# A change to a kernel

A Trainium2 kernel in Tile for eight cores. Each change is traced through the code before it is run; then its result is given, and at the end why.

## The inputs

From the reference program:

~~~python
D_MODEL = 2048
BATCH = 1
SEQ = 256
DEPTH = 1
HEAD_DIM = 64
A_HEADS = 16
A_KV_HEADS = 4
A_WINDOW = 128
A_BLOCK = 128
B_HEADS = 8
B_BLOCK = 256
B_TOPK = 3
B_QCHUNK = 32
C_HEADS = 8
C_LATENT = 128
IDX_HEADS = 8
IDX_DIM = 32
C_TOPK_MAX = 256
C_QCHUNK = 128
REL_BUCKETS = 32
REL_MAX_DIST = 2048
N_ATTN_HEADS = A_HEADS + B_HEADS + C_HEADS
PEER_HEADS = 8
PEER_KEYS = 128
PEER_N = PEER_KEYS * PEER_KEYS
PEER_QDIM = 256
PEER_TOPK = 16
PEER_TCHUNK = 128
EPS = 1e-6
NEG = -1e30
IN_SPLITS = (A_HEADS * HEAD_DIM, A_KV_HEADS * HEAD_DIM, A_KV_HEADS * HEAD_DIM,
             B_HEADS * HEAD_DIM, B_HEADS * HEAD_DIM, B_HEADS * HEAD_DIM,
             C_HEADS * HEAD_DIM, C_LATENT, IDX_HEADS * IDX_DIM, IDX_DIM, IDX_HEADS,
             D_MODEL, D_MODEL, D_MODEL)
IN_COLS = sum(IN_SPLITS)
kernel_name = "hybrid_gated_swa_moba_dsa_peer"
_drawn_inputs = setup_float32
def setup_float32(seed: int = 0) -> dict:
    key = jax.random.key(0)
    ks = jax.random.split(key, 18)
    def nrm(k, shape, scale):
        return jax.random.normal(k, shape, jnp.float32) * scale
    L = DEPTH
    return {
        "x": nrm(ks[0], (BATCH, SEQ, D_MODEL), 1.0),
        "rel_bias": nrm(ks[1], (REL_BUCKETS, N_ATTN_HEADS), 0.5),
        "g_mix": 1.0 + nrm(ks[2], (L, D_MODEL), 0.02),
        "w_in": nrm(ks[3], (L, D_MODEL, IN_COLS), D_MODEL ** -0.5),
        "a_sinks": nrm(ks[4], (L, A_HEADS), 0.5),
        "c_lat_gain": 1.0 + nrm(ks[5], (L, C_LATENT), 0.02),
        "c_w_uk": nrm(ks[6], (L, C_LATENT, C_HEADS, HEAD_DIM), C_LATENT ** -0.5),
        "c_w_uv": nrm(ks[7], (L, C_LATENT, C_HEADS, HEAD_DIM), C_LATENT ** -0.5),
        "w_br_a": nrm(ks[8], (L, A_HEADS * HEAD_DIM, D_MODEL), (A_HEADS * HEAD_DIM) ** -0.5),
        "w_br_b": nrm(ks[9], (L, B_HEADS * HEAD_DIM, D_MODEL), (B_HEADS * HEAD_DIM) ** -0.5),
        "w_br_c": nrm(ks[10], (L, C_HEADS * HEAD_DIM, D_MODEL), (C_HEADS * HEAD_DIM) ** -0.5),
        "w_out": nrm(ks[11], (L, D_MODEL, D_MODEL), D_MODEL ** -0.5),
        "g_ffn": 1.0 + nrm(ks[12], (L, D_MODEL), 0.02),
        "peer_w_q": nrm(ks[13], (L, D_MODEL, PEER_HEADS * PEER_QDIM), D_MODEL ** -0.5),
        "peer_sub_keys": nrm(ks[14], (L, PEER_HEADS, 2, PEER_KEYS, PEER_QDIM // 2), (PEER_QDIM // 2) ** -0.5),
        "peer_u": nrm(ks[15], (L, PEER_N, D_MODEL), D_MODEL ** -0.5),
        "peer_v": nrm(ks[16], (L, PEER_N, D_MODEL), 0.25),
        "g_final": 1.0 + nrm(ks[17], (D_MODEL,), 0.02),
    }
def setup_float32(seed=0):
    import zlib
    import numpy as np
    out = dict(_drawn_inputs(seed))
    spreads = {}
    factors = {'a_sinks': 23.462, 'c_lat_gain': 5.347, 'g_ffn': 10.319, 'g_final': 7.969}
    for name, (base, spread) in spreads.items():
        noise = np.random.default_rng([zlib.crc32(name.encode()), seed]).standard_normal(out[name].shape)
        drawn = base * np.exp(spread * noise) if base else spread * noise
        out[name] = __import__('jax').numpy.asarray(drawn.astype(out[name].dtype))
    for name, factor in factors.items():
        out[name] = (out[name] * factor).astype(out[name].dtype)
    return out
def setup_inputs():
    return {k: jnp.asarray(v).astype(jnp.bfloat16) for k, v in setup_float32(0).items()}
~~~

## The kernel

This version passes the check below. Parts that the changes do not touch are left out, as marked.

~~~python
import math
import numpy as np
import ml_dtypes
from concourse import bass, mybir
BF = mybir.dt.bfloat16
F32 = mybir.dt.float32
U32 = mybir.dt.uint32
ALU = mybir.AluOpType
AF = mybir.ActivationFunctionType
AX = mybir.AxisListType
ALLC = ("core_a", "core_b", "hbm")
GRP = [list(range(8))]
NEG = -1e30
EPS = 1e-6
def input_shard_spec():
    return {
        "a_sinks": (None, ALLC),
        "c_w_uk": (None, None, ALLC, None),
        "c_w_uv": (None, None, ALLC, None),
        "w_br_a": (None, None, ALLC),
        "w_br_b": (None, None, ALLC),
        "w_br_c": (None, None, ALLC),
# ... lines 23 to 30 left out
def _bucket(d):
    if d < 16:
        return max(d, 0)
    large = 16 + int(np.float32(np.log(np.float32(d) / np.float32(16))) / np.float32(math.log(128.0)) * np.float32(16))
    return min(large, 31)
def _const_tables():
# ... lines 37 to 41 left out
    for u in range(512):
        d = 255 - u
        if d >= 0:
            cb[_bucket(d), 384 + u] = 1.0
        else:
            cb[32, 384 + u] = NEG
        if d >= 128:
# ... lines 49 to 63 left out
    io = np.repeat(np.arange(128), 32)[None, :].astype(bf)
    return cb.astype(bf), cf, eye, caus, lanes, io
def kernel(tc, ins, outs):
    nc = tc.nc
# ... lines 68 to 75 left out
    val_d = nc.dram_tensor("toep_val", [4, 512], BF, kind="Internal")
    def exchange(items):
        with tc.collective(replica_groups=GRP, shared_outs=[o for o, *_ in items], sems=1) as cc:
            (recv,) = cc.sems
            n = 0
            for o, i, kind, pat in items:
                n += cc.remote_dma_broadcast_einops(o, i, remote_sem=recv, **{kind: pat})
            cc.wait_inc(recv, n, acquire=[o for o, *_ in items])
    P0 = tc.sbuf_pool(name="p0", bufs=1)
    p0 = P0.__enter__()
    psc = tc.psum_pool(name="ps", bufs=1)
    ps = psc.__enter__()
    def ptr(nm="tr"):
        return ps.tile([128, 1024], BF, name=nm, tag="tr", bufs=2)
    def pmm(nm="mm"):
        return ps.tile([128, 512], F32, name=nm, tag="mm", bufs=3)
    def psm(nm="sm"):
        return ps.tile([128, 512], F32, name=nm, tag="sm", bufs=3)
    P1 = tc.sbuf_pool(name="p1", bufs=1)
    p1 = P1.__enter__()
    ET = mybir.EngineType
    MAN1 = tc.manual_schedule(engines={ET.PE, ET.DVE, ET.Activation, ET.SP})
    MAN1.__enter__()
    DEP = mybir.DependencyInfo(mybir.DependencyClass.Sync, mybir.DependencyReason.DATA)
    flight = []
    gate = [None]
    def ld(dst, src, depth=4):
        i = nc.sync.dma_start(out=dst, in_=src)
        if len(flight) >= depth:
            tc.add_manual_dep(i.ins, flight[-depth].ins.name, DEP, reason="pace")
        if gate[0] is not None:
            tc.add_manual_dep(i.ins, gate[0].ins.name, DEP, reason="gate")
            gate[0] = None
        flight.append(i)
    def after(i):
        gate[0] = i
    x = p1.tile([128, 2, 2048], BF, name="x", tag="x")
    xv = ins["x"].rearrange("b (a p) d -> p (b a) d", p=128)
    cb = p0.tile([128, 1408], BF, name="cb")
    gv = p0.tile([18, 128], BF, name="gv")
# ... lines 116 to 119 left out
    nc.scalar.dma_start(out=gv[16:18, :], in_=ins["g_ffn"].rearrange("l (k p) -> (l k) p", p=128))
    spid = nc.sync.partition_id()
    identb, antib, twoI = cb[:, 0:128], cb[:, 128:256], cb[:, 256:384]
    oh = cb[0:33, 384:896]
    cf = p0.tile([128, 256], F32, name="cf")
    selsum, hmask, iota16, identf = cf[:, 0:32], cf[:, 32:48], cf[:, 48:64], cf[:, 128:256]
    win = ins["w_in"].rearrange("l (k p) c -> p (l k) c", p=128)
    kcol = spid // 2 * 64
    def wcols(dst, width, col):
        ld(dst, win[:, :, bass.ds(col, width)])
    widx = p1.tile([128, 16, 53], BF, name="widx", tag="widx")
    wcols(widx[:], 53, spid * 53 + 3584)
    relo = p0.tile([33, 4], BF, name="relo")
    nc.vector.memset(relo[32:33, :], 1.0)
    rb = ins["rel_bias"]
    ld(relo[0:32, 0:2], rb[:, bass.ds(spid * 2, 2)])
    ld(relo[0:32, 2:3], rb[:, bass.ds(spid + 16, 1)])
    ld(relo[0:32, 3:4], rb[:, bass.ds(spid + 24, 1)])
    ld(cb[0:33, 384:1408], cb_d[0:33, 384:1408])
    ld(cf[:], cf_d[:, :])
    w3 = p1.tile([128, 16, 128], BF, name="wqbqc", tag="wqbqc")
    wcols(w3[:, :, 0:64], 64, spid * 64 + 1536)
    wcols(w3[:, :, 64:128], 64, spid * 64 + 3072)
    ld(cb[:, 128:384], cb_d[:, 128:384])
    w1 = p1.tile([128, 16, 128], BF, name="wqa", tag="wqa")
    wcols(w1[:], 128, spid * 128)
    w2 = p1.tile([128, 16, 128], BF, name="wka", tag="wka")
    wcols(w2[:, :, 0:64], 64, kcol + 1024)
    sel = p0.tile([128, 2, 32], F32, name="sel")
    ld(sel[:], eye_d[:, :].rearrange("(a p) c -> p a c", p=128)[:, :, bass.ds(spid * 32, 32)])
    cmask = p0.tile([32, 256], F32, name="cmask")
    ld(cmask[:], caus_d[bass.ds(spid * 32, 32), :])
    uv = ins["peer_u"].rearrange("l (i j) d -> j (l i) d", j=128)
    vv = ins["peer_v"].rearrange("l (i j) d -> j (l i) d", j=128)
    epsr = p0.tile([128, 2], F32, name="nhalf")
    nc.vector.memset(epsr[:], -0.5)
    onesf = p0.tile([128, 128], F32, name="onesf")
    nc.vector.memset(onesf[:], 1.0)
    zero = p1.tile([128, 512], BF, name="zero", tag="th2")
    nc.vector.memset(zero[:], 0.0)
    wg = [p1.tile([128, 16, 256], BF, name="wg%d" % ty, tag="wg", bufs=2) for ty in range(2)]
    xo = p1.tile([128, 2, 256], BF, name="xo")
    wbra = p1.tile([128, 8, 256], BF, name="wbra")
    wbrbc = p1.tile([128, 8, 256], BF, name="wbrbc")
    wq = p0.tile([128, 16, 256], BF, name="wq")
    UT = [p0.tile([128, 8, 16, 128], BF, name="UT%d" % b, tag="uv%d" % b) for b in range(2)]
    uns = {}
    def uload(i):
        uns[i] = p0.tile([128, 2048], BF, name="un", tag="un", bufs=3)
        ld(uns[i][:], uv[:, i, :])
    def u_steps(i, engs="VA"):
        for hf in range(2):
            pt = ptr("put")
            for k8 in range(8):
                k = hf * 8 + k8
                nc.tensor.transpose(pt[:, k8 * 128:k8 * 128 + 128], uns[i][:, k * 128:k * 128 + 128], identb)
                if k8 % 2:
                    yield
            dst = UT[i // 8][:, i % 8, hf * 8:hf * 8 + 8, :].rearrange("p a b -> p (a b)")
            if engs[hf] == "V":
                nc.vector.tensor_copy(dst, pt[:])
            else:
                nc.scalar.activation(dst, pt[:], AF.Copy)
    def utrans(i, engs="VA"):
        for _ in u_steps(i, engs):
            pass
    def rsqrt_mean(dst, src, n, w):
        tmp = p0.tile([128, w], F32, name="rstmp")
        nc.vector.tensor_scalar(tmp[:], src, 1.0 / n, EPS, op0=ALU.mult, op1=ALU.add)
        nc.gpsimd.tensor_tensor(dst, tmp[:], epsr[:, 0:w], ALU.pow)
    def row_broadcast(src, nm):
        dg = p0.tile([128, 2, 128], F32, name="dg" + nm)
        for a in range(2):
            nc.vector.tensor_scalar(dg[:, a, :], identf, src[:, a:a + 1], None, op0=ALU.mult)
        pb = psm("pb" + nm)
        nc.tensor.matmul(pb[:, 0:256], lhsT=onesf[:], rhs=dg[:].rearrange("p a c -> p (a c)"), start=True, stop=True)
        rbc = p0.tile([128, 256], F32, name="rbc" + nm)
        nc.scalar.activation(rbc[:], pb[:, 0:256], AF.Copy)
        return rbc
    fillq = []
    def fill(n):
        while n > 0 and fillq:
            if next(fillq[0], 0) == 0:
                fillq.pop(0)
            else:
                n -= 1
    def fill_all():
        fill(10 ** 9)
    warm = psm("warm")
    for _ in range(11):
        nc.tensor.matmul(warm[:], lhsT=zero[:, 0:128], rhs=zero[:], start=True, stop=True)
    junk = p1.tile([128, 2, 2, 1024], BF, name="junk", tag="wout")
    ssx = p0.tile([128, 2, 2], F32, name="ssx")
    def stats(hf):
        x0, x1 = x[:, 0, hf * 1024:hf * 1024 + 1024], x[:, 1, hf * 1024:hf * 1024 + 1024]
        nc.scalar.activation(junk[:, 0, hf, :], x0, AF.Square, accum_out=ssx[:, 0, hf:hf + 1])
        nc.vector.scalar_tensor_tensor(junk[:, 1, hf, :], x1, 1.0, x1, op0=ALU.mult, op1=ALU.mult, accum_out=ssx[:, 1, hf:hf + 1])
    stats(0)
    pg = ptr("pgv")
    nc.tensor.transpose(pg[:, 0:18], gv[:], identb[0:18, 0:18])
    gT = p0.tile([128, 18], F32, name="gT")
    nc.vector.tensor_copy(gT[:], pg[:, 0:18])
    stats(1)
    zsc = p0.tile([128, 2], F32, name="zsc")
    xh = p1.tile([128, 16, 256], BF, name="xh")
    xl = p1.tile([128, 16, 256], BF, name="xl", tag="xl")
    pix = [psm("pix%d" % a) for a in range(2)]
    pj3 = pmm("pj3")
    def xt(q):
        pt = ptr("pxt")
        for k4 in range(4):
            for a in range(2):
                nc.tensor.transpose(pt[:, k4 * 256 + a * 128:k4 * 256 + a * 128 + 128], x[:, a, (4 * q + k4) * 128:(4 * q + k4 + 1) * 128], identb)
        for k4 in range(4):
            k = 4 * q + k4
            src = pt[:, k4 * 256:k4 * 256 + 256]
            nc.scalar.activation(xh[:, k, :], src, AF.Copy, scale=gT[:, k:k + 1])
            nc.vector.scalar_tensor_tensor(xl[:, k, :], src, gT[:, k:k + 1], xh[:, k, :], op0=ALU.mult, op1=ALU.subtract)
    def pixq(q):
        for k in range(4 * q, 4 * q + 4):
            for a in range(2):
                for half, src in enumerate((xh, xl)):
                    nc.tensor.matmul(pix[a][:, 0:53], lhsT=src[:, k, a * 128:(a + 1) * 128], rhs=widx[:, k, :],
                                     start=half == 0 and k == 0, stop=half == 1 and k == 15)
    def pj3q(q):
        for k in range(4 * q, 4 * q + 4):
            nc.tensor.matmul(pj3[:, 0:256], lhsT=w3[:, k, :], rhs=xh[:, k, :], start=k == 0, stop=k == 15)
    xt(0)
    xt(1)
    pv = psm("pval")
    nc.tensor.matmul(pv[0:4, 0:512], lhsT=relo[0:33, :], rhs=oh, start=True, stop=True)
    xt(2)
    ss1 = p0.tile([128, 2], F32, name="ss1")
    nc.vector.tensor_tensor(ss1[:], ssx[:, :, 0], ssx[:, :, 1], ALU.add)
    r = p0.tile([128, 2], F32, name="r")
    rsqrt_mean(r[:], ss1[:], 2048, 2)
    pixq(0)
    pj3q(0)
    xt(3)
    vsb = p1.tile([4, 512], BF, name="vsb")
    pixq(1)
    pj3q(1)
    pixq(2)
    pj3q(2)
    pixq(3)
    ixs = p1.tile([128, 2, 53], F32, name="ixs")
    for a in range(2):
        li = nc.vector.tensor_scalar(ixs[:, a, :], pix[a][:, 0:53], r[:, a:a + 1], None, op0=ALU.mult)
    idx = p1.tile([128, 2, 8, 53], F32, name="idx", tag="idx")
    nc.vector.tensor_copy(vsb[:], pv[0:4, 0:512])
    nc.vector.memset(vsb[0:2, 0:128], NEG)
    exchange([(idx[:], ixs[:], "repeat", "R p a f -> S p a R f")])
    idxv = idx[:].rearrange("p a r f -> p a (r f)")
    va = val_d[:, :]
    toep = p1.tile([128, 4, 256], BF, name="toep", tag="widx")
    ld(val_d[:, :], vsb[:])
    after(li)
    w4 = p1.tile([128, 16, 64], BF, name="wkb", tag="wkb")
    wcols(w4[:], 64, spid * 64 + 2048)
    w5 = p1.tile([128, 16, 128], BF, name="wvv", tag="wvv")
    wcols(w5[:, :, 0:64], 64, kcol + 1280)
    ld(toep[:], bass.AP(tensor=va.tensor, offset=va.offset, ap=[[1, 128], [512, 4], [1, 256]]))
    wcols(w5[:, :, 64:128], 64, spid * 64 + 2560)
    cgain = p0.tile([128, 128], BF, name="cgain")
    ld(cgain[:], ins["c_lat_gain"][:, :].to_broadcast([128, 128]))
    wuk2 = p0.tile([128, 2, 64], BF, name="wuk2")
    ukv = ins["c_w_uk"].rearrange("l c h d -> c (l h) d")
    ld(wuk2[:, 0:1, :], ukv)
    ld(wuk2[:, 1:2, :], ukv)
    snk = p0.tile([128, 2], BF, name="snk")
    ld(snk[:], ins["a_sinks"][:, :].to_broadcast([128, 2]))
    wuv = p0.tile([128, 1, 64], BF, name="wuv")
    ld(wuv[:], ins["c_w_uv"].rearrange("l c h d -> c (l h) d"))
    wcols(wg[0][:], 256, spid * 256 + 4008)
    wcols(wg[1][:], 256, spid * 256 + 6056)
    skn = p0.tile([128, 2, 128], BF, name="skn")
    ld(skn[:], ins["peer_sub_keys"].rearrange("l h a k d -> k (l h a) d"))
    iotaI = p0.tile([128, 16], F32, name="iotaI")
    ld(iotaI[:], lanes_d[0:1, bass.ds(spid * 16, 16)].to_broadcast([128, 16]))
    gfin = p0.tile([128, 256], BF, name="gfin")
    ld(gfin[:], ins["g_final"][:].unsqueeze(0).to_broadcast([128, 256]))
    pj3q(3)
    rbc = row_broadcast(r, "1")
    nc.vector.tensor_scalar(zsc[:], gT[:, 16:18], 0.5, None, op0=ALU.mult)
    sel4 = p1.tile([128, 2, 4, 32], F32, name="sel4")
    nc.vector.tensor_copy(sel4[:], sel[:].unsqueeze(2).to_broadcast([128, 2, 4, 32]))
    def scaled(dst, src, sc, n0, n1, nm):
        t = p1.tile([128, 256], F32, name="st" + nm, tag="gt", bufs=3)
        nc.scalar.activation(t[n0:n1, :], src, AF.Copy, scale=sc)
        nc.gpsimd.tensor_tensor(dst, t[n0:n1, :], rbc[n0:n1, :], ALU.mult)
    qb = p1.tile([64, 256], BF, name="qb")
    qcf = p1.tile([128, 256], F32, name="qcf")
    qch = p1.tile([128, 2, 256], BF, name="qch")
    def pj3_steps():
        for k in range(16):
            nc.tensor.matmul(pj3[64:128, 256:512], lhsT=w3[:, k, 64:128], rhs=xl[:, k, :], start=k == 0, stop=k == 15)
            yield 1
        nc.scalar.activation(qcf[64:128, :], pj3[64:128, 256:512], AF.Copy)
        nc.vector.tensor_tensor(qcf[64:128, :], pj3[64:128, 0:256], qcf[64:128, :], ALU.add)
        nc.vector.scalar_tensor_tensor(qcf[64:128, :], qcf[64:128, :], 0.125, rbc[64:128, :], op0=ALU.mult, op1=ALU.mult)
        nc.gpsimd.tensor_copy(qch[64:128, 0, :], qcf[64:128, :])
        nc.gpsimd.tensor_tensor(qch[64:128, 1, :], qcf[64:128, :], qch[64:128, 0, :], ALU.subtract)
    qa = p1.tile([128, 256], BF, name="qa")
    ka = p1.tile([128, 256], BF, name="ka")
    kb = p1.tile([64, 256], BF, name="kb")
    vsbt = p1.tile([128, 2, 128], BF, name="vsbt")
    def proj_steps(w, width, nm, done):
        p = pmm("pj" + nm)
        for k in range(16):
            nc.tensor.matmul(p[0:width, 0:256], lhsT=w[:, k, 0:width], rhs=xh[:, k, :], start=k == 0, stop=k == 15)
            yield 1
        done(p)
    def v_steps():
        p = pmm("pjv")
        for a in range(2):
            for k in range(16):
                nc.tensor.matmul(p[:, a * 128:a * 128 + 128], lhsT=xh[:, k, a * 128:(a + 1) * 128], rhs=w5[:, k, :], start=k == 0, stop=k == 15)
                if k % 2:
                    yield 1
            nc.scalar.activation(vsbt[:, a, :], p[:, a * 128:a * 128 + 128], AF.Copy, scale=r[:, a:a + 1])
    th = {}
    late = []
    def flush_tanh():
        while late:
            ty, dt, gt = late.pop(0)
            nc.scalar.activation(th[ty][:, dt, :], gt[:], AF.Tanh)
    def gate_steps(ty):
        th[ty] = p1.tile([128, 2, 256], F32, name="th%d" % ty, tag=("wkb", "rl", "th2")[ty])
        for dt in range(2):
            p = pmm("pgt")
            for k in range(16):
                nc.tensor.matmul(p[:, 0:256], lhsT=wg[ty][:, k, dt * 128:dt * 128 + 128], rhs=xh[:, k, :], start=k == 0, stop=k == 15)
                yield 1
            gt = p1.tile([128, 256], F32, name="gt", tag="gt", bufs=3)
            nc.scalar.activation(gt[:], p[:, 0:256], AF.Copy, scale=0.5)
            nc.gpsimd.tensor_tensor(gt[:], gt[:], rbc[:], ALU.mult)
            if late:
                flush_tanh()
            late.append((ty, dt, gt))
    nc.gpsimd.tensor_copy(w2[:, :, 64:128], w2[:, :, 0:64])
    for _ in proj_steps(w1, 128, "1", lambda p: scaled(qa[:], p[:, 0:256], 0.125, 0, 128, "1")):
        pass
    scaled(qb[:], pj3[0:64, 0:256], 0.125, 0, 64, "3")
    fillq.append(proj_steps(w2, 128, "2", lambda p: scaled(ka[:], p[:, 0:256], 1.0, 0, 128, "2")))
    fillq.append(proj_steps(w4, 64, "4", lambda p: scaled(kb[:], p[0:64, 0:256], 1.0, 0, 64, "4")))
    fillq.append(v_steps())
    fillq.append(pj3_steps())
    fillq.append(gate_steps(0))
    fillq.append(gate_steps(1))
    fill(12)
    ikT = p1.tile([32, 256], F32, name="ikT")
    pk = psm("pik")
# ... lines 372 to 374 left out
    iqT = p1.tile([32, 8, 32], F32, name="iqT")
    pq = psm("piq")
    for h in range(8):
        for a in range(2):
            nc.tensor.matmul(pq[0:32, h * 32:h * 32 + 32], lhsT=idxv[:, a, 128 + 32 * h:160 + 32 * h], rhs=sel[:, a, :], start=a == 0, stop=a == 1)
    nc.scalar.activation(iqT[:].rearrange("p h q -> p (h q)"), pq[0:32, 0:256], AF.Copy)
    pw = psm("piw")
    for a in range(2):
        nc.tensor.matmul(pw[:, 0:8], lhsT=sel4[:, a, :, :].rearrange("p h q -> p (h q)"), rhs=idxv[:, a, 416:424], start=a == 0, stop=a == 1)
    iwp = p1.tile([128, 2], F32, name="iwp")
    iwj = p1.tile([128, 2, 8], F32, name="iwj")
    for g in range(2):
        nc.vector.tensor_tensor_reduce(out=iwj[:, g, :], in0=pw[:, 0:8], in1=hmask[:, g * 8:g * 8 + 8], scale=1.0, scalar=0.0,
                                       op0=ALU.mult, op1=ALU.add, accum_out=iwp[:, g:g + 1])
    rl = p1.tile([128, 2, 256], F32, name="rl", tag="rl")
    pl = []
    for g in range(2):
        pl.append(psm("plg"))
        nc.tensor.matmul(pl[g][:, 0:256], lhsT=iqT[:, 4 * g:4 * g + 4, :].rearrange("p h q -> p (h q)"), rhs=ikT[:], start=True, stop=True)
        nc.vector.tensor_scalar(rl[:, g, :], pl[g][:, 0:256], 0.0, iwp[:, g:g + 1], op0=ALU.max, op1=ALU.mult)
    fill(6)
    psc2 = psm("psc")
    for g in range(2):
        nc.tensor.matmul(psc2[0:32, 0:256], lhsT=selsum, rhs=rl[:, g, :], start=g == 0, stop=g == 1)
    sc = p1.tile([32, 256], F32, name="sc")
    nc.vector.tensor_tensor(sc[:], psc2[0:32, 0:256], cmask[:], ALU.add)
    m8 = p1.tile([32, 8], F32, name="m8")
    mx = p1.tile([128, 8], F32, name="mx")
    ngm = p1.tile([128, 8], F32, name="ngm")
    zz = p1.tile([128, 8], F32, name="zz")
    rz = p1.tile([128, 8], F32, name="rz")
    ske = p1.tile([128, 4], F32, name="ske")
    def scores(hd, qt):
        s = psm("ps%d%d" % (hd, qt))
        n = 128 * (qt + 1)
        sv = s[:, 0:n]
        qs = slice(qt * 128, qt * 128 + 128)
        nc.tensor.matmul(sv, lhsT=antib, rhs=toep[:, hd, 256 - n:256], start=True, stop=False)
        if hd < 2:
            o = hd * 64
            nc.tensor.matmul(sv, lhsT=qa[o:o + 64, qs], rhs=ka[o:o + 64, 0:n], start=False, stop=True)
        elif hd == 2:
            nc.tensor.matmul(sv, lhsT=qb[:, qs], rhs=kb[:, 0:n], start=False, stop=True)
        else:
            for x1, x2_ in ((0, 0), (0, 1), (1, 0)):
                nc.tensor.matmul(sv, lhsT=qab[:, x1, qs], rhs=cnT[:, x2_, 0:n], start=False, stop=False)
        return sv
    def smax(hd, qt):
        c = hd * 2 + qt
        nc.vector.reduce_max(mx[:, c:c + 1], sv[hd, qt], axis=AX.X)
        if hd < 2:
            nc.vector.tensor_scalar(ngm[:, c:c + 1], mx[:, c:c + 1], snk[:, hd:hd + 1], -1.0, op0=ALU.max, op1=ALU.mult)
        else:
            nc.vector.tensor_scalar(ngm[:, c:c + 1], mx[:, c:c + 1], -1.0, None, op0=ALU.mult)
    def sexp(hd):
        for qt in range(2):
            n = 128 * (qt + 1)
            c = hd * 2 + qt
            pr[hd, qt] = p1.tile([128, 256], BF, name="pr%d%d" % (hd, qt), tag="pr", bufs=4)
            nc.scalar.activation(pr[hd, qt][:, 0:n], sv[hd, qt], AF.Exp, bias=ngm[:, c:c + 1], accum_out=zz[:, c:c + 1])
            if hd < 2:
                nc.scalar.activation(ske[:, c:c + 1], snk[:, hd:hd + 1], AF.Exp, bias=ngm[:, c:c + 1])
    def norm(hd, eng=None):
        c = hd * 2
        if hd < 2:
            nc.vector.tensor_tensor(zz[:, c:c + 2], zz[:, c:c + 2], ske[:, c:c + 2], ALU.add)
        nc.vector.reciprocal(rz[:, c:c + 2], zz[:, c:c + 2])
        for qt in range(2):
            n = 128 * (qt + 1)
            (eng or nc.gpsimd).tensor_scalar(pr[hd, qt][:, 0:n], pr[hd, qt][:, 0:n], rz[:, c + qt:c + qt + 1], None, op0=ALU.mult)
    ya_l = p1.tile([128, 256], BF, name="ya_l")
    yb_l = p1.tile([64, 256], BF, name="yb_l")
    yc_l = p1.tile([128, 256], BF, name="yc_l")
    yA = p1.tile([128, 8, 256], BF, name="yA", tag="x")
    yBC = p1.tile([128, 8, 256], BF, name="yBC", tag="wka")
    def ptrans(hd, fast=False):
        prs = (pr[hd, 0], pr[hd, 1])
        pp = ptr("ppt%d" % hd)
        nc.tensor.transpose(pp[:, 0:128], prs[0][:, 0:128], identb)
        nc.tensor.transpose(pp[:, 128:256], prs[1][:, 0:128], identb)
        nc.tensor.transpose(pp[:, 256:384], prs[1][:, 128:256], identb)
        pT = p1.tile([128, 384], BF, name="pT%d" % hd, tag="pT", bufs=2)
        if fast:
            nc.vector.tensor_copy(pT[:], pp[:, 0:384])
        else:
            nc.scalar.activation(pT[:], pp[:, 0:384], AF.Copy)
        return pT
    def values(hd, pT):
        py = psm("py%d" % hd)
        if hd < 3:
            vs = slice(64, 128) if hd == 2 else slice(0, 64)
            v0, v1 = vsbt[:, 0, vs], vsbt[:, 1, vs]
            o = 64 if hd == 1 else 0
            dst = py[o:o + 64, 0:256]
            nc.tensor.matmul(dst, lhsT=v0, rhs=pT[:, 0:256], start=True, stop=False)
            nc.tensor.matmul(dst[:, 128:256], lhsT=v1, rhs=pT[:, 256:384], start=False, stop=True)
            return nc.scalar.activation(yb_l[:] if hd == 2 else ya_l[o:o + 64, :], dst, AF.Copy)
        nc.tensor.matmul(py[:, 0:256], lhsT=cnh[:, 0, 0, :], rhs=pT[:, 0:256], start=True, stop=False)
        nc.tensor.matmul(py[:, 128:256], lhsT=cnh[:, 0, 1, :], rhs=pT[:, 256:384], start=False, stop=True)
        oc = p1.tile([128, 256], BF, name="oc", tag="pr", bufs=4)
        nc.scalar.activation(oc[:], py[:, 0:256], AF.Copy)
        py2 = psm("py2")
        nc.tensor.matmul(py2[64:128, 0:256], lhsT=wuv[:, 0, :], rhs=oc[:], start=True, stop=True)
        return nc.scalar.activation(yc_l[64:128, :], py2[64:128, 0:256], AF.Copy)
    ssc = p1.tile([128, 2], F32, name="ssc")
    cj = p1.tile([128, 128], F32, name="cj")
    rc = p1.tile([128, 2], F32, name="rc")
    cn = p1.tile([128, 2, 128], F32, name="cn")
    cnh = p1.tile([128, 2, 2, 128], BF, name="cnh")
    cnT = p1.tile([128, 2, 256], BF, name="cnT")
    wukT = p1.tile([128, 128], BF, name="wukT")
    qab = p1.tile([128, 2, 256], BF, name="qab")
    def top(n):
        for _ in range(n):
            nc.vector.max(m8[:], sc[:])
            yield 1
            nc.vector.match_replace(sc[:], m8[:], sc[:], -3e38)
            yield 1
    tg = top(8)
    def t64(n=1):
        for _ in range(n):
            next(tg, 0)
    pr = {}
    sv = {}
    def mxop(hd, qt):
        nc.vector.reduce_max(mx[:, hd * 2 + qt:hd * 2 + qt + 1], sv[hd, qt], axis=AX.X)
    t64(2)
    fill(20)
    for a in range(2):
        nc.vector.tensor_tensor_reduce(out=cj[:], in0=idxv[:, a, 0:128], in1=idxv[:, a, 0:128], scale=1.0, scalar=0.0,
                                       op0=ALU.mult, op1=ALU.add, accum_out=ssc[:, a:a + 1])
        t64()
    rsqrt_mean(rc[:], ssc[:], 128, 2)
    t64()
    for qt in range(2):
        sv[0, qt] = scores(0, qt)
    fill(6)
    for a in range(2):
        nc.vector.scalar_tensor_tensor(cn[:, a, :], idxv[:, a, 0:128], rc[:, a:a + 1], cgain[:], op0=ALU.mult, op1=ALU.mult)
        nc.gpsimd.tensor_copy(cnh[:, 0, a, :], cn[:, a, :])
        nc.gpsimd.tensor_tensor(cnh[:, 1, a, :], cn[:, a, :], cnh[:, 0, a, :], ALU.subtract)
        t64()
    for qt in range(2):
        smax(0, qt)
        t64()
    fill(8)
    sv[1, 0] = scores(1, 0)
    sexp(0)
    t64()
    smax(1, 0)
    t64()
    fill(8)
    sv[1, 1] = scores(1, 1)
    pct = ptr("pct")
    for a in range(2):
        for hl in range(2):
# ... lines 531 to 535 left out
    t64()
    fill(8)
    nc.scalar.activation(cnT[:].rearrange("p a t -> p (a t)"), pct[:, 0:512], AF.Copy)
    nc.scalar.activation(wukT[:], pct[:, 512:640], AF.Copy)
    sexp(1)
    t64()
    tA0 = ptrans(0)
    fill(6)
    sv[2, 0] = scores(2, 0)
    t64()
    norm(1)
    sv[2, 1] = scores(2, 1)
    smax(2, 0)
    values(0, tA0)
    t64(20)
    mk = p1.tile([32, 256], BF, name="mk")
    mi = nc.vector.tensor_scalar(mk[:], sc[:], -2e38, NEG, op0=ALU.is_gt, op1=ALU.mult)
    mka = p1.tile([32, 8, 256], BF, name="mka", tag="wout")
    exchange([(mka[:], mk[:], "repeat", "R p f -> S p R f")])
# ... lines 555 to 557 left out
    wg.append(p1.tile([128, 16, 256], BF, name="wg2", tag="wg", bufs=2))
    wcols(wg[2][:], 256, spid * 256 + (4008 + 2048 * 2))
    ld(wbrbc[64:128, :, :], ins["w_br_c"].rearrange("l (k p) c -> p (l k) c", p=64))
    ld(xo[:], xv[:, :, bass.ds(spid * 256, 256)])
    smax(2, 1)
    sexp(2)
    fill(4)
    pqa = psm("pqab")
    for hl in range(2):
        nc.tensor.matmul(pqa[:, 0:256], lhsT=wukT[64:128, :], rhs=qch[64:128, hl, :], start=hl == 0, stop=hl == 1)
    nc.scalar.activation(qab[:, 0, :], pqa[:, 0:256], AF.Copy)
    nc.vector.tensor_tensor(qab[:, 1, :], pqa[:, 0:256], qab[:, 0, :], ALU.subtract)
    tA1 = ptrans(1)
    fill(4)
    norm(2)
    values(1, tA1)
    for qt in range(2):
        sv[3, qt] = scores(3, qt)
    tB = ptrans(2)
    fill(6)
    values(2, tB)
    exchange([(yA[:], ya_l[:], "repeat", "R p f -> S p R f"),
# ... lines 580 to 585 left out
    norm(3, nc.vector)
    fill(12)
    tC = ptrans(3, True)
    fill(6)
    ci = values(3, tC)
    exchange([(yBC[64:128, :, :], yc_l[64:128, :], "repeat", "R p f -> S p R f")])
    fill_all()
    flush_tanh()
    wout = p1.tile([128, 16, 256], BF, name="wout", tag="wout")
    after(ci)
    ld(wout[:, 0:8, :], ins["w_out"].rearrange("l (k p) c -> p (l k) c", p=128)[:, 0:8, :])
    ld(wout[:, 8:16, :], ins["w_out"].rearrange("l (k p) c -> p (l k) c", p=128)[:, 8:16, :])
    for i in range(2):
        uload(i)
    mg = p1.tile([128, 2, 256], BF, name="mg")
    mt = [p1.tile([128, 512], F32, name="mt%d" % ty, tag=("idx", "wqbqc", "wvv")[ty]) for ty in range(3)]
    def branch(ty):
        o = (slice(0, 128), slice(0, 64), slice(64, 128))[ty]
        w, yy = (wbra, yA) if ty == 0 else (wbrbc, yBC)
        p = pmm("pbr%d" % ty)
        for dt in range(2):
            for k in range(8):
                nc.tensor.matmul(p[:, dt * 256:dt * 256 + 256], lhsT=w[o, k, dt * 128:dt * 128 + 128], rhs=yy[o, k, :], start=k == 0, stop=k == 7)
        nc.vector.scalar_tensor_tensor(mt[ty][:], th[ty][:].rearrange("p a t -> p (a t)"), 1.0, p[:], op0=ALU.add, op1=ALU.mult)
    branch(0)
    branch(1)
    nc.vector.tensor_tensor(mt[0][:], mt[0][:], mt[1][:], ALU.add)
    fillq.append(gate_steps(2))
    fill_all()
    flush_tanh()
    mga = p1.tile([128, 8, 2, 256], BF, name="mga", tag="xl")
    p = pmm("pbr2")
    for dt in range(2):
        d = slice(dt * 256, dt * 256 + 256)
        for k in range(8):
            nc.tensor.matmul(p[:, d], lhsT=wbrbc[64:128, k, dt * 128:dt * 128 + 128], rhs=yBC[64:128, k, :], start=k == 0, stop=k == 7)
        nc.vector.scalar_tensor_tensor(mt[2][:, d], th[2][:, dt, :], 1.0, p[:, d], op0=ALU.add, op1=ALU.mult)
        mgi = nc.vector.tensor_tensor(mg[:, dt, :], mt[0][:, d], mt[2][:, d], ALU.add)
    exchange([(mga[:], mg[:], "repeat", "R p a f -> S p R a f")])
    after(mgi)
# ... lines 626 to 630 left out
    zl = p0.tile([128, 2, 256], BF, name="zl")
    sq = p1.tile([128, 2, 256], F32, name="sq", tag="wqa")
    x2T = p0.tile([128, 2, 256], F32, name="x2T")
    px2 = [pmm("px2%d" % dt) for dt in range(2)]
    for dt in range(2):
        dst = px2[dt][:, 0:256]
        for a in range(2):
            nc.tensor.matmul(dst[:, a * 128:a * 128 + 128], lhsT=xo[:, a, dt * 128:dt * 128 + 128], rhs=twoI, start=a == 0, stop=False)
    for dt in range(2):
        dst = px2[dt][:, 0:256]
        for k in range(16):
            nc.tensor.matmul(dst, lhsT=wout[:, k, dt * 128:dt * 128 + 128], rhs=mga[:, k // 2, k % 2, :], start=False, stop=k == 15)
        nc.vector.tensor_scalar(zl[:, dt, :], dst, zsc[:, dt:dt + 1], None, op0=ALU.mult)
        nc.scalar.activation(sq[:, dt, :], dst, AF.Square, scale=0.5)
        nc.scalar.activation(x2T[:, dt, :], dst, AF.Copy, scale=0.5)
    pss = psm("pss")
    for a in range(2):
        for dt in range(2):
            nc.tensor.matmul(pss[:, a:a + 1], lhsT=sq[:, dt, a * 128:a * 128 + 128], rhs=onesf[:, 0:1], start=dt == 0, stop=dt == 1)
    ssl = p0.tile([128, 2], F32, name="ssl")
# ... lines 651 to 654 left out
    za = p2.tile([128, 8, 2, 256], BF, name="za", tag="za")
    ssa = p0.tile([128, 8, 2], F32, name="ssa")
# ... lines 657 to 661 left out
    utrans(2, "VA")
    zk = lambda k: za[:, k // 2, k % 2, :]
    ss2 = p0.tile([128, 2], F32, name="ss2")
    nc.vector.reduce_sum(ss2[:], ssa[:].rearrange("p r a -> p a r"), axis=AX.X)
    r2 = p0.tile([128, 2], F32, name="r2")
    rsqrt_mean(r2[:], ss2[:], 2048, 2)
    MAN1.__exit__(None, None, None)
    SPM = tc.manual_schedule(engines={ET.SP, ET.PE})
    SPM.__enter__()
    pkt = ptr("pkt")
    for hf in range(2):
        nc.tensor.transpose(pkt[:, hf * 128:hf * 128 + 128], skn[:, hf, :], identb)
    kT = p2.tile([128, 2, 128], BF, name="kT")
    nc.vector.tensor_copy(kT[:].rearrange("p a k -> p (a k)"), pkt[:, 0:256])
    qh = p2.tile([128, 2, 2, 256], BF, name="qh")
    for hf in range(2):
# ... lines 678 to 684 left out
    S = p2.tile([128, 2, 2, 128], F32, name="S", tag="S")
    slots = p2.tile([128, 2, 3, 16], BF, name="slots")
    for a in range(2):
        p = psm("psk")
        for hf in range(2):
# ... lines 690 to 692 left out
    for a in range(2):
        v16 = p2.tile([128, 2, 16], F32, name="v16", tag="v16", bufs=2)
        i16 = p2.tile([128, 2, 16], U32, name="i16", tag="i16", bufs=2)
        if16 = p2.tile([128, 2, 16], F32, name="if16", tag="if16", bufs=2)
        for hf in range(2):
            wk = p2.tile([128, 128], F32, name="wk", tag="wk", bufs=2)
# ... lines 699 to 704 left out
        cand = p2.tile([128, 16, 16], F32, name="cand", tag="cand", bufs=2)
        nc.vector.tensor_tensor(cand[:], v16[:, 0, :].unsqueeze(2).to_broadcast([128, 16, 16]), v16[:, 1, :].unsqueeze(1).to_broadcast([128, 16, 16]), ALU.add)
        cw = p2.tile([128, 256], F32, name="cw", tag="cw", bufs=2)
        cfl = cand[:].rearrange("p a b -> p (a b)")
        t16 = p2.tile([128, 16], F32, name="t16", tag="t16", bufs=2)
        pos = p2.tile([128, 16], U32, name="pos", tag="pos", bufs=2)
# ... lines 711 to 715 left out
        nm = p2.tile([128, 1], F32, name="nm", tag="nm", bufs=2)
        nc.vector.tensor_scalar(nm[:], t16[:, 0:1], -1.0, None, op0=ALU.mult)
        ge = p2.tile([128, 16], F32, name="ge", tag="ge", bufs=2)
        gz = p2.tile([128, 1], F32, name="gz", tag="gz", bufs=2)
# ... lines 720 to 722 left out
        pab = p2.tile([128, 2, 16], U32, name="pab", tag="pab", bufs=2)
        nc.vector.tensor_scalar(pab[:, 0, :], pos[:], 4, None, op0=ALU.logical_shift_right)
        nc.vector.tensor_scalar(pab[:, 1, :], pos[:], 15, None, op0=ALU.bitwise_and)
        pabf = p2.tile([128, 2, 16], F32, name="pabf", tag="pabf", bufs=2)
        nc.vector.tensor_copy(pabf[:], pab[:])
        for hf in range(2):
            eq = p2.tile([128, 16, 16], F32, name="eq", tag="eq", bufs=2)
# ... lines 730 to 733 left out
    io = p2.tile([128, 128, 32], BF, name="io", tag="io")
    ld(io[:].rearrange("p a b -> p (a b)"), io_d[0:1, :].to_broadcast([128, 4096]))
    HA = p2.tile([128, 16, 256], BF, name="HA")
    H = HA
    V1 = p2.tile([128, 8, 2048], BF, name="V1")
    G = p2.tile([128, 16, 256], BF, name="G")
    def a_steps(i):
        p = pmm("pA")
        for k in range(16):
            nc.tensor.matmul(p[:, 0:256], lhsT=UT[i // 8][:, i % 8, k, :], rhs=zk(k), start=k == 0, stop=k == 15)
            yield
        ag = p2.tile([128, 256], F32, name="ag", tag="ag", bufs=3)
        nc.vector.tensor_tensor(ag[:], p[:, 0:256], rbc2[:], ALU.mult)
        nc.scalar.activation(HA[:, i, :], ag[:], AF.Gelu_apprx_tanh)
    def g_steps():
        for c in range(8):
            oj = p2.tile([128, 128, 32], BF, name="oj", tag="oj", bufs=2)
            nc.vector.tensor_tensor(oj[:], sl[:, 256 + c * 32:288 + c * 32].unsqueeze(1).to_broadcast([128, 128, 32]), io[:], ALU.is_equal)
            pgm = psm("pG")
            for t in range(32):
                nc.tensor.matmul(pgm[:, t * 16:t * 16 + 16], lhsT=oj[:, :, t], rhs=woi[:, :, c * 32 + t], start=True, stop=True)
                yield
            nc.scalar.activation(G[:, :, c * 32:c * 32 + 32], pgm[:].rearrange("p (t i) -> p i t", i=16), AF.Copy)
    def run(g, n=10 ** 6):
        for _ in range(n):
            if next(g, 0) == 0:
                return
    GS = 9
# ... lines 762 to 775 left out
    slT = p2.tile([16, 768], BF, name="slT")
    nc.vector.tensor_copy(slT[:], psl[0:16, 0:768])
    sl = p2.tile([128, 768], BF, name="sl")
    exchange([(sl[:], slT[:], "repeat", "R p f -> S (R p) f")])
    woi = p2.tile([128, 16, 256], BF, name="woi", tag="woi")
    iotaIb = p2.tile([128, 16], BF, name="iotaIb")
# ... lines 782 to 803 left out
    V2 = p0.tile([128, 8, 2048], BF, name="V2", tag="uv0")
    for q in range(4):
        ld(V2[:, 2 * q:2 * q + 2, :], vv[:, 8 + 2 * q:10 + 2 * q, :])
    x2n = p2.tile([128, 2, 4, 64], F32, name="x2n", tag="S")
# ... lines 808 to 812 left out
    rvb = p2.tile([128, 2, 4, 8, 64], BF, name="rvb", tag="za")
    fab = p2.tile([128, 2, 8, 129], F32, name="fab", tag="woi")
    for a in range(2):
        rv = rvb[:, a, :, :, :]
        fa = fab[:, a, :, :]
        for ch in range(4):
# ... lines 819 to 823 left out
            vo = p2.tile([128, 8, 64], BF, name="vo", tag="ag", bufs=3)
            nc.scalar.activation(vo[:].rearrange("p s f -> p (s f)"), p[:], AF.Copy)
            exchange([(rv[:, ch, :, :], vo[:], "rearrange", "R p S f -> S p R f")])
        x3 = p2.tile([128, 4, 64], F32, name="x3", tag="cand", bufs=2)
        nc.vector.reduce_sum(x3[:], rv.rearrange("p c r f -> p c f r"), axis=AX.X)
        nc.vector.tensor_tensor(x3[:], x3[:], x2n[:, a, :, :], ALU.add)
        fin = p2.tile([128, 129], F32, name="fin", tag="eq", bufs=2)
        x3f = x3[:].rearrange("p c f -> p (c f)")
        sqj = p2.tile([128, 256], F32, name="sqj", tag="cw", bufs=2)
        s3 = p2.tile([128, 1], F32, name="s3", tag="s3", bufs=2)
# ... lines 834 to 837 left out
        s3a = p2.tile([128, 1], F32, name="s3a", tag="s3a", bufs=2)
        nc.vector.reduce_sum(s3a[:], fa[:, :, 128:129].rearrange("p r o -> p (r o)"), axis=AX.X)
        r3 = p2.tile([128, 1], F32, name="r3", tag="r3", bufs=2)
        rsqrt_mean(r3[:], s3a[:], 2048, 1)
        ot = p2.tile([128, 8, 256], BF, name="ot", tag="io")
# ... lines 843 to 849 left out
~~~

## The check

Each version is built for the chip and then run in the instruction-level simulator with its race detector on. The run must end, and the outputs must be finite and agree with the reference within bounds. A version can fail by a data race, a semaphore race, a deadlock, NaN or inf, wrong values, a read of memory that it has not written, or a refusal by the build. The simulator fills memory that was never written with NaN and refuses most reads of bytes that still belong to an earlier tile. Tile gives a tile its slot at its first write; tiles of one tag take their slots in the order in which the code first writes them, while other ready work may be reordered; a deadlock over slots is found when the kernel is built. The race detector takes semaphore waits and drains, with what follows from them, as order. Queue order serves between TensorE's matmuls and transposes, except in the row-tile case below; on another engine it does not order a compute instruction's write after an earlier compute instruction's read, whatever the distance. It also counts as data races, when nothing orders them, two engines on one PSUM bank and 32-partition quadrant, reads included; two matmuls from different row tiles of one tiling mode into one bank and quadrant; and two Pool instructions in which different Q7 cores both read or both write the same 16 partitions, the cores being counted from each operand's start partition. A wait on an engine's compute instruction covers its earlier compute instructions. Most reads of SBUF or PSUM bytes last written under another tensor's name are refused, padding included.

## Change 1, to the kernel above

~~~diff
--- before.py
+++ after.py
@@ -109,7 +109,13 @@
         flight.append(i)
     def after(i):
         gate[0] = i
-    x = p1.tile([128, 2, 2048], BF, name="x", tag="x")
+    early = p0.tile([128, 16384], BF, name="early", tag="uv1")
+    x = early[:, 0:4096].rearrange("p (a d) -> p a d", a=2)
+    xT = early[:, 4096:8192].rearrange("p (k t) -> p k t", k=16)
+    wf = early[:, 8192:10240].bitcast(F32).rearrange("p (k c) -> p k c", k=16)
+    w3h = early[:, 10240:12288].rearrange("p (k c) -> p k c", k=16)
+    junk = early[:, 12288:14336].rearrange("p (a c) -> p a c", a=2)
+    wih = early[:, 14336:16032].rearrange("p (h k c) -> p h k c", h=2, k=16)
     xv = ins["x"].rearrange("b (a p) d -> p (b a) d", p=128)
     cb = p0.tile([128, 1408], BF, name="cb")
     gv = p0.tile([18, 128], BF, name="gv")
@@ -137,14 +143,14 @@
     ld(relo[0:32, 3:4], rb[:, bass.ds(spid + 24, 1)])
     ld(cb[0:33, 384:1408], cb_d[0:33, 384:1408])
     ld(cf[:], cf_d[:, :])
-    w3 = p1.tile([128, 16, 128], BF, name="wqbqc", tag="wqbqc")
-    wcols(w3[:, :, 0:64], 64, spid * 64 + 1536)
-    wcols(w3[:, :, 64:128], 64, spid * 64 + 3072)
     ld(cb[:, 128:384], cb_d[:, 128:384])
     w1 = p1.tile([128, 16, 128], BF, name="wqa", tag="wqa")
     wcols(w1[:], 128, spid * 128)
     w2 = p1.tile([128, 16, 128], BF, name="wka", tag="wka")
     wcols(w2[:, :, 0:64], 64, kcol + 1024)
+    w3 = p1.tile([128, 16, 128], BF, name="wqbqc", tag="wqbqc")
+    wcols(w3[:, :, 0:64], 64, spid * 64 + 1536)
+    wcols(w3[:, :, 64:128], 64, spid * 64 + 3072)
     sel = p0.tile([128, 2, 32], F32, name="sel")
     ld(sel[:], eye_d[:, :].rearrange("(a p) c -> p a c", p=128)[:, :, bass.ds(spid * 32, 32)])
     cmask = p0.tile([32, 256], F32, name="cmask")
@@ -162,12 +168,14 @@
     wbra = p1.tile([128, 8, 256], BF, name="wbra")
     wbrbc = p1.tile([128, 8, 256], BF, name="wbrbc")
     wq = p0.tile([128, 16, 256], BF, name="wq")
-    UT = [p0.tile([128, 8, 16, 128], BF, name="UT%d" % b, tag="uv%d" % b) for b in range(2)]
+    UT = [p0.tile([128, 8, 16, 128], BF, name="UT0", tag="uv0")]
     uns = {}
     def uload(i):
         uns[i] = p0.tile([128, 2048], BF, name="un", tag="un", bufs=3)
         ld(uns[i][:], uv[:, i, :])
     def u_steps(i, engs="VA"):
+        if i == 8:
+            UT.append(p0.tile([128, 8, 16, 128], BF, name="UT1", tag="uv1"))
         for hf in range(2):
             pt = ptr("put")
             for k8 in range(8):
@@ -208,60 +216,60 @@
     warm = psm("warm")
     for _ in range(11):
         nc.tensor.matmul(warm[:], lhsT=zero[:, 0:128], rhs=zero[:], start=True, stop=True)
-    junk = p1.tile([128, 2, 2, 1024], BF, name="junk", tag="wout")
     ssx = p0.tile([128, 2, 2], F32, name="ssx")
     def stats(hf):
         x0, x1 = x[:, 0, hf * 1024:hf * 1024 + 1024], x[:, 1, hf * 1024:hf * 1024 + 1024]
-        nc.scalar.activation(junk[:, 0, hf, :], x0, AF.Square, accum_out=ssx[:, 0, hf:hf + 1])
-        nc.vector.scalar_tensor_tensor(junk[:, 1, hf, :], x1, 1.0, x1, op0=ALU.mult, op1=ALU.mult, accum_out=ssx[:, 1, hf:hf + 1])
+        nc.scalar.activation(junk[:, 0, :], x0, AF.Square, accum_out=ssx[:, 0, hf:hf + 1])
+        nc.vector.scalar_tensor_tensor(junk[:, 1, :], x1, 1.0, x1, op0=ALU.mult, op1=ALU.mult, accum_out=ssx[:, 1, hf:hf + 1])
     stats(0)
     pg = ptr("pgv")
     nc.tensor.transpose(pg[:, 0:18], gv[:], identb[0:18, 0:18])
     gT = p0.tile([128, 18], F32, name="gT")
     nc.vector.tensor_copy(gT[:], pg[:, 0:18])
-    stats(1)
     zsc = p0.tile([128, 2], F32, name="zsc")
+    ss1 = p0.tile([128, 2], F32, name="ss1")
+    r = p0.tile([128, 2], F32, name="r")
     xh = p1.tile([128, 16, 256], BF, name="xh")
-    xl = p1.tile([128, 16, 256], BF, name="xl", tag="xl")
     pix = [psm("pix%d" % a) for a in range(2)]
-    pj3 = pmm("pj3")
-    def xt(q):
-        pt = ptr("pxt")
+    def gcol(n):
+        return gT[:, 0:16].unsqueeze(2).to_broadcast([128, 16, n])
+    def xt(q, pt):
         for k4 in range(4):
             for a in range(2):
                 nc.tensor.transpose(pt[:, k4 * 256 + a * 128:k4 * 256 + a * 128 + 128], x[:, a, (4 * q + k4) * 128:(4 * q + k4 + 1) * 128], identb)
-        for k4 in range(4):
-            k = 4 * q + k4
-            src = pt[:, k4 * 256:k4 * 256 + 256]
-            nc.scalar.activation(xh[:, k, :], src, AF.Copy, scale=gT[:, k:k + 1])
-            nc.vector.scalar_tensor_tensor(xl[:, k, :], src, gT[:, k:k + 1], xh[:, k, :], op0=ALU.mult, op1=ALU.subtract)
     def pixq(q):
         for k in range(4 * q, 4 * q + 4):
             for a in range(2):
-                for half, src in enumerate((xh, xl)):
-                    nc.tensor.matmul(pix[a][:, 0:53], lhsT=src[:, k, a * 128:(a + 1) * 128], rhs=widx[:, k, :],
+                for half in range(2):
+                    nc.tensor.matmul(pix[a][:, 0:53], lhsT=xT[:, k, a * 128:(a + 1) * 128], rhs=wih[:, half, k, :],
                                      start=half == 0 and k == 0, stop=half == 1 and k == 15)
-    def pj3q(q):
-        for k in range(4 * q, 4 * q + 4):
-            nc.tensor.matmul(pj3[:, 0:256], lhsT=w3[:, k, :], rhs=xh[:, k, :], start=k == 0, stop=k == 15)
-    xt(0)
-    xt(1)
+    def evac(q, pt):
+        d = xT[:, 4 * q:4 * q + 4, :].rearrange("p k t -> p (k t)")
+        if q % 2 == 0:
+            nc.vector.tensor_copy(d, pt[:])
+        else:
+            nc.scalar.activation(d, pt[:], AF.Copy)
+    pts = [ptr("pxt%d" % q) for q in range(2)]
+    xt(0, pts[0])
+    xt(1, pts[1])
+    evac(0, pts[0])
+    evac(1, pts[1])
+    stats(1)
+    pts = [ptr("pxt%d" % q) for q in range(2, 4)]
+    nc.vector.tensor_tensor(wf[:, :, 0:53], widx[:], gcol(53), ALU.mult)
+    xt(2, pts[0])
+    xt(3, pts[1])
+    evac(2, pts[0])
+    evac(3, pts[1])
+    nc.vector.tensor_copy(wih[:, 0, :, :], wf[:, :, 0:53])
+    nc.vector.tensor_tensor(wih[:, 1, :, :], wf[:, :, 0:53], wih[:, 0, :, :], ALU.subtract)
+    nc.vector.tensor_tensor(ss1[:], ssx[:, :, 0], ssx[:, :, 1], ALU.add)
+    rsqrt_mean(r[:], ss1[:], 2048, 2)
+    for q in range(4):
+        pixq(q)
     pv = psm("pval")
     nc.tensor.matmul(pv[0:4, 0:512], lhsT=relo[0:33, :], rhs=oh, start=True, stop=True)
-    xt(2)
-    ss1 = p0.tile([128, 2], F32, name="ss1")
-    nc.vector.tensor_tensor(ss1[:], ssx[:, :, 0], ssx[:, :, 1], ALU.add)
-    r = p0.tile([128, 2], F32, name="r")
-    rsqrt_mean(r[:], ss1[:], 2048, 2)
-    pixq(0)
-    pj3q(0)
-    xt(3)
     vsb = p1.tile([4, 512], BF, name="vsb")
-    pixq(1)
-    pj3q(1)
-    pixq(2)
-    pj3q(2)
-    pixq(3)
     ixs = p1.tile([128, 2, 53], F32, name="ixs")
     for a in range(2):
         li = nc.vector.tensor_scalar(ixs[:, a, :], pix[a][:, 0:53], r[:, a:a + 1], None, op0=ALU.mult)
@@ -276,7 +284,7 @@
     after(li)
     w4 = p1.tile([128, 16, 64], BF, name="wkb", tag="wkb")
     wcols(w4[:], 64, spid * 64 + 2048)
-    w5 = p1.tile([128, 16, 128], BF, name="wvv", tag="wvv")
+    w5 = p1.tile([128, 16, 128], BF, name="w5", tag="w5")
     wcols(w5[:, :, 0:64], 64, kcol + 1280)
     ld(toep[:], bass.AP(tensor=va.tensor, offset=va.offset, ap=[[1, 128], [512, 4], [1, 256]]))
     wcols(w5[:, :, 64:128], 64, spid * 64 + 2560)
@@ -298,7 +306,8 @@
     ld(iotaI[:], lanes_d[0:1, bass.ds(spid * 16, 16)].to_broadcast([128, 16]))
     gfin = p0.tile([128, 256], BF, name="gfin")
     ld(gfin[:], ins["g_final"][:].unsqueeze(0).to_broadcast([128, 256]))
-    pj3q(3)
+    for k in range(16):
+        nc.vector.tensor_scalar(xh[:, k, :], xT[:, k, :], gT[:, k:k + 1], None, op0=ALU.mult)
     rbc = row_broadcast(r, "1")
     nc.vector.tensor_scalar(zsc[:], gT[:, 16:18], 0.5, None, op0=ALU.mult)
     sel4 = p1.tile([128, 2, 4, 32], F32, name="sel4")
@@ -310,9 +319,15 @@
     qb = p1.tile([64, 256], BF, name="qb")
     qcf = p1.tile([128, 256], F32, name="qcf")
     qch = p1.tile([128, 2, 256], BF, name="qch")
+    w3l = p1.tile([128, 16, 64], BF, name="w3l", tag="w3l")
     def pj3_steps():
+        pj3 = pmm("pj3")
         for k in range(16):
-            nc.tensor.matmul(pj3[64:128, 256:512], lhsT=w3[:, k, 64:128], rhs=xl[:, k, :], start=k == 0, stop=k == 15)
+            nc.tensor.matmul(pj3[:, 0:256], lhsT=w3h[:, k, :], rhs=xT[:, k, :], start=k == 0, stop=k == 15)
+            yield 1
+        scaled(qb[:], pj3[0:64, 0:256], 0.125, 0, 64, "3")
+        for k in range(16):
+            nc.tensor.matmul(pj3[64:128, 256:512], lhsT=w3l[:, k, :], rhs=xT[:, k, :], start=k == 0, stop=k == 15)
             yield 1
         nc.scalar.activation(qcf[64:128, :], pj3[64:128, 256:512], AF.Copy)
         nc.vector.tensor_tensor(qcf[64:128, :], pj3[64:128, 0:256], qcf[64:128, :], ALU.add)
@@ -359,7 +374,9 @@
     nc.gpsimd.tensor_copy(w2[:, :, 64:128], w2[:, :, 0:64])
     for _ in proj_steps(w1, 128, "1", lambda p: scaled(qa[:], p[:, 0:256], 0.125, 0, 128, "1")):
         pass
-    scaled(qb[:], pj3[0:64, 0:256], 0.125, 0, 64, "3")
+    nc.vector.tensor_tensor(w3h, w3[:], gcol(128), ALU.mult)
+    nc.vector.tensor_tensor(wf, w3[:, :, 64:128], gcol(64), ALU.mult)
+    nc.vector.tensor_tensor(w3l[:], wf, w3h[:, :, 64:128], ALU.subtract)
     fillq.append(proj_steps(w2, 128, "2", lambda p: scaled(ka[:], p[:, 0:256], 1.0, 0, 128, "2")))
     fillq.append(proj_steps(w4, 64, "4", lambda p: scaled(kb[:], p[0:64, 0:256], 1.0, 0, 64, "4")))
     fillq.append(v_steps())
@@ -598,7 +615,7 @@
     for i in range(2):
         uload(i)
     mg = p1.tile([128, 2, 256], BF, name="mg")
-    mt = [p1.tile([128, 512], F32, name="mt%d" % ty, tag=("idx", "wqbqc", "wvv")[ty]) for ty in range(3)]
+    mt = [p1.tile([128, 512], F32, name="mt%d" % ty, tag=("idx", "wqbqc", "w5")[ty]) for ty in range(3)]
     def branch(ty):
         o = (slice(0, 128), slice(0, 64), slice(64, 128))[ty]
         w, yy = (wbra, yA) if ty == 0 else (wbrbc, yBC)
~~~

### Trace

1. Hunks in order.
   - `x` becomes a view of `early` (p0, tag `uv1`, 32 KiB), with views `xT`, `wf`, `w3h`, `junk` and `wih`.
   - The `w3` load moves behind `w1` and `w2`.
   - `UT` starts with one entry. UT1 is made when `u_steps(8)` runs.
   - The tile `junk` (tag `wout`) and the tile `xl` (tag `xl`) go. `stats` writes a two-row junk.
   - `xt` and `pixq` are rewritten, `evac` is new, `pj3q` is removed, and `pv` moves behind `pixq`.
   - `w5` changes tag from `wvv` to `w5`, and `mt[2]` follows.
   - `xh` is now built on VectorE from `xT`.
   - `pj3_steps` allocates `pj3`, runs 16 + 16 matmuls and scales `qb` between them. `w3l` is new.
   - `scaled(qb…)` leaves the main line, and three VectorE ops build `w3h`, `wf` and `w3l`.

2. Do the views of `early` fit and stay apart? x covers 0–4095 and xT covers 4096–8191 (16×256). wf covers 8192–10239, which is 1024 fp32 = 16×64. w3h covers 10240–12287 (16×128), junk 12288–14335 (2×1024), and wih 14336–16031 (2·16·53 = 1696). The end, 16032, is below 16384. The views are disjoint, and the fp32 view starts at byte 16384, which is aligned.

3. Space. Tag `uv1` stays at 32 KiB. Tag `x` shrinks from 8 KiB to yA's 4 KiB, `w3l` adds 2 KiB, and tags `wout` and `xl` keep 8 KiB through `wout` and `mga`. The printed lines show no growth. Whether a left-out line still uses `wvv` is not shown.

4. PSUM tag `tr`, two slots. The order is pgv, pxt0, pxt1, pxt2, pxt3. pxt1 takes pgv's slot after the `gT` copy, which stands earlier on VectorE. pxt2 waits for `evac(0)` and pxt3 for `evac(1)`, and both evacuations are coded before `xt(2)`. There is no cycle here.

5. PSUM tag `sm`, three slots. warm, pix0 and pix1 fill them. `pval` is now first written after `pixq`, and it reuses warm's slot, whose last accessor is an earlier matmul. `pb1` reuses pix0's slot once `ixs` is computed. This order also holds.

6. Index projection. `wf[:, :, 0:53]` is written from `widx` and `gT`. `wih[:, 0]` is its bf16 rounding and `wih[:, 1]` the remainder. All 53 columns and 16 k are written before `pixq(0)`. Group pix[a] starts at half 0, k 0 and stops at half 1, k 15. xT holds exact bf16 copies of x, so the hi/lo split now lies in the weights. Each a has its own bank, so neither `first_mm` clears the other's bits. The values look equivalent.

7. `xh[:, k, :]` is written for k = 0..15 before `proj_steps(w1…)`. Its inputs are SBUF, with a `[P,1]` scalar `gT`. `w3h` and `w3l` come from `w3`, loaded earlier. `wf` is written in full, 64 columns, before `w3l` reads it. All bytes carry the name `early`, so no foreign name is read.

8. `pj3` as one bank: the first group covers partitions 0–127, columns 0–255, and is complete. The second group starts at partitions 64–127, columns 256–511. Its `first_mm` clears bits in quadrants 2 and 3 but no data, as the Trainium skill's PSUM page states. The finished sums in columns 0–255 survive. The ScalarE read of `pj3[0:64]` lies in quadrants 0 and 1, and the bank's tracked dependencies order it too.

9. Does the fill schedule still reach the consumers? The queue holds w2 (16 yields), w4 (16), v (8 per a, 16), then pj3. The first three total 48. The old pj3 had 16 yields, ending at 64, so its tail ran on request 65. The new one has 32, ending at 80, so its tail, which writes `qcf` and `qch`, runs on request 81. `scaled(qb…)` runs on request 65. In `fill`, an exhausted generator is popped without lowering n, so n counts yields exactly.

10. Running total of the printed fills: `fill(12)` gives 12, then `fill(6)` 18, and `fill(20)` 38. scores(0) needs `ka`, made at request 17, which is satisfied. `fill(6)` gives 44, `fill(8)` 52, `fill(8)` 60, `fill(8)` after the pct block 68, and `fill(6)` after `ptrans(0)` 74.

11. At 74, `scores(2, 0)` reads `qb` (request 65) and `kb` (request 33). Both exist. `values(0, tA0)` reads `vsbt[:, 1, …]`, made at request 49. It exists as well.

12. Next comes `fill(4)` after `sexp(2)`, giving 78. Then `nc.tensor.matmul(pqa[:, 0:256], lhsT=wukT[64:128, :], rhs=qch[64:128, hl, :], …)` is issued. At 78 the generator has yielded 16 + 14 times, so it stands after k = 13 of the second group. Matmuls k = 14 and 15 and the five tail instructions have not been emitted. The only writers of `qch` are the two GpSimd lines in that tail, so both pqa matmuls read a tile that nothing has written in program order.

13. Can something unseen supply the missing three requests? Lines 372–374 must make `pk` into `ikT`. Lines 555–557 must hold the loads of `wbra` and of the lower half of `wbrbc`, and perhaps a use of `mi`. Lines 531–535 must hold the pct transposes for cn and wuk2, `smax(1, 1)` and `norm(0)`, which leaves about one line. A fill there is not excluded, but the printed lines give 78 against 81.

14. Could dependency tracking rescue the read? It records a read against earlier writes, and here there are none. The later GpSimd write would be ordered after the read, not before it. PE is under the manual schedule, so the matmul keeps its coded place ahead of k = 14. `qch[64:128]` is therefore read before any write, on every schedule.

15. Remaining places. `UT[1]` exists only after `u_steps(8)`. The calls for i ≥ 8 are left out, so their order is not judged. UT1's first write needs the release of `early`, whose last readers are the pj3 matmuls. The fills, `fill_all()` at the latest, emit those before any printed u step. Tags `wqbqc` and `w5` pass to `mt` after `fill_all()` too.

16. Weighing: views, banks and arithmetic close. The doubled yield count of `pj3_steps` does not, since the pqa matmuls come at request 78 and `qch` is made at 81. The forecast is a read of never-written memory at `qch`. A build refusal or a stall of the slotless tile is the second possibility, and NaN carried onward through `qab` the third.

Verdict before the run: it reads memory that it has not written, or goes out of bounds (chance of passing: 7 in 100).

### Result

The version read memory that it had not written, or went out of bounds.

~~~text
concourse.bass_interp.WorkerFailure: Worker process crashed during simulation: 1 (exit code 1), 2 (exit code 1), 3 (exit code 1), 4 (exit code 1), 5 (exit code 1), 6 (exit code 1), 7 (exit code 1), 8 (exit code 1)
Worker 1 raised RuntimeError: Attempt to read data for sbuf tensor qch_355 (id: 52) accessed memory that's uninitialized
(The other workers' errors are in this exception's `raised`, and on stderr.)
~~~

## Trying a fix

Steps 9, 10 and 12 of the trace found this fault. Worker 1's message names `qch` as uninitialized: the `pqa` matmuls stand at request 78, while its writers run on request 81. The doubled `pj3_steps` set it off. The repair tried supplies three more requests before `pqa`.

~~~diff
--- before.py
+++ after.py
@@ -579,5 +579,5 @@
     smax(2, 1)
     sexp(2)
-    fill(4)
+    fill(7)
     pqa = psm("pqab")
     for hl in range(2):
~~~

The total before `pqa` becomes 81, so both `qch` writes are emitted first; a left-out fill could only raise it. `qb`, `kb` and `vsbt` already met their readers. `gate_steps(0)` still ends in `fill_all()`, and the `wg[2]` load waits for its matmuls, yet its reader and `branch` come later. No tile is added. The remaining risk is a fault the read hid, such as a late `UT1` call in left-out lines or wrong values. Chance of passing: 80 in 100.

The patched version passed the check.

The run confirms that fill(7) closes the gap and that no second fault stood behind it in the simulator; the patched version was not run on a chip. It cures the fault and keeps the whole change. Its cost is in order alone: matmuls k = 14 and 15, the tail of `pj3_steps` and the first matmul of `gate_steps(0)` now precede `pqa`, and each later fill starts three requests further on. The printed count meets 81 with nothing to spare, so on that count one more yield ahead of the tail of `pj3_steps` would bring the fault back.

## Why change 1 failed

The rule comes from the code: a Python generator emits instructions only when advanced, and a read issued before its write has no producer to wait for. The earlier kernel was protected by its count alone: `pj3_steps` had 16 yields, so its tail ran on request 65, ahead of 78. A chip would be harmed too: by the code, the matmul would take stale SBUF bytes as queries, giving wrong scores (not run).

The trace in hindsight. The forecast was right. Step 12 decided it, on the counts of steps 9 and 10, which hold on a recount.

Step 13 rested on left-out lines and a guess at their contents ("leaves about one line"). The result settles that no hidden fill closed the gap. It also settles step 16's second and third possibilities: the build accepted the kernel, and the simulator refused the read before any NaN was carried through `qab`. Step 15 left the calls with i ≥ 8 unjudged. The patched version keeps the `early` and `UT1` arrangement and passes.

To carry over. When a generator in a fill queue gains yields or changes place, or when a fill or a consumer changes, recount the requests issued before each consumer of what the queue emits, and compare each count with the request on which the writes it needs are emitted.
